# A change to a kernel

A Trainium2 kernel in Tile. Each change is traced through the code before it is run; then its result is given, and at the end why.

## The inputs

From the reference program:

~~~python
D_MODEL = 1024
BATCH = 1
SEQ = 1024
DEPTH = 2
N_MIXERS = 2
N_POOL_LAYERS = (DEPTH + 1) // 2
N_GDN_LAYERS = DEPTH // 2
PLE_DIM = 256
D_FF = 4 * D_MODEL
POOL_WINDOWS = (2, 4, 8, 16)
N_POOL_GROUPS = len(POOL_WINDOWS)
POOL_GROUP = D_MODEL // N_POOL_GROUPS
GDN_HEADS = 8
GDN_HEAD_DIM = 128
GDN_KEY_DIM = GDN_HEADS * GDN_HEAD_DIM
GDN_VAL_DIM = GDN_HEADS * GDN_HEAD_DIM
GDN_CONV_DIM = 2 * GDN_KEY_DIM + GDN_VAL_DIM
GDN_IN_DIM = GDN_CONV_DIM + GDN_VAL_DIM + 2 * GDN_HEADS
CONV_WIDTH = 4
CHUNK = 64
DEEPNORM_ALPHA = (2.0 * DEPTH) ** 0.25
DEEPNORM_BETA = (8.0 * DEPTH) ** -0.25
LN_EPS = 1e-5
RMS_EPS = 1e-6
L2_EPS = 1e-6
kernel_name = "pool_gdn_deepnorm_hybrid"
_drawn_inputs = setup_inputs
def setup_inputs(seed: int = 0) -> dict:
    key = jax.random.key(seed)
    ks = jax.random.split(key, 20)
    f32 = jnp.float32
    nrm = lambda k, s: jax.random.normal(k, s, f32)
    dt = jnp.exp(jax.random.uniform(ks[9], (N_GDN_LAYERS, GDN_HEADS), f32,
                                    math.log(1e-3), math.log(1e-1)))
    return {
        "x": nrm(ks[0], (BATCH, SEQ, D_MODEL)),
        "p": nrm(ks[1], (DEPTH, BATCH, SEQ, PLE_DIM)),
        "ln_gain": 1.0 + 0.02 * nrm(ks[2], (DEPTH, 2, D_MODEL)),
        "ln_bias": 0.02 * nrm(ks[3], (DEPTH, 2, D_MODEL)),
        "pool_w": nrm(ks[4], (N_POOL_LAYERS, N_POOL_GROUPS, POOL_GROUP, POOL_GROUP)) * (POOL_GROUP ** -0.5) * DEEPNORM_BETA,
        "pool_b": 0.02 * nrm(ks[5], (N_POOL_LAYERS, N_POOL_GROUPS, POOL_GROUP)),
        "pool_scale": 1.0 + 0.1 * nrm(ks[6], (N_POOL_LAYERS, D_MODEL)),
        "gdn_w_in": nrm(ks[7], (N_GDN_LAYERS, D_MODEL, GDN_IN_DIM)) * (D_MODEL ** -0.5),
        "gdn_conv": nrm(ks[8], (N_GDN_LAYERS, CONV_WIDTH, GDN_CONV_DIM)) * (CONV_WIDTH ** -0.5),
        "gdn_a_log": jnp.log(jax.random.uniform(ks[10], (N_GDN_LAYERS, GDN_HEADS), f32, 1.0, 16.0)),
        "gdn_dt_bias": dt + jnp.log(-jnp.expm1(-dt)),
        "gdn_norm_w": 1.0 + 0.02 * nrm(ks[11], (N_GDN_LAYERS, GDN_HEAD_DIM)),
        "gdn_w_out": nrm(ks[12], (N_GDN_LAYERS, GDN_VAL_DIM, D_MODEL)) * (GDN_VAL_DIM ** -0.5) * DEEPNORM_BETA,
        "mlp_w1": nrm(ks[13], (DEPTH, D_MODEL, D_FF)) * (D_MODEL ** -0.5),
        "mlp_w2": nrm(ks[14], (DEPTH, D_FF, D_MODEL)) * (D_FF ** -0.5) * DEEPNORM_BETA,
        "ple_gate_w": nrm(ks[15], (DEPTH, D_MODEL, D_MODEL)) * (D_MODEL ** -0.5),
        "ple_gate_b": 0.02 * nrm(ks[16], (DEPTH, D_MODEL)),
        "ple_proj": nrm(ks[17], (DEPTH, PLE_DIM, D_MODEL)) * (PLE_DIM ** -0.5),
    }
def setup_inputs(seed=0):
    import zlib
    import numpy as np
    out = dict(_drawn_inputs(seed))
    spreads = {}
    factors = {'pool_b': 3.969, 'gdn_a_log': 2.749, 'gdn_norm_w': 8.0, 'ple_gate_b': 8.0}
    for name, (base, spread) in spreads.items():
        noise = np.random.default_rng([zlib.crc32(name.encode()), seed]).standard_normal(out[name].shape)
        drawn = base * np.exp(spread * noise) if base else spread * noise
        out[name] = __import__('jax').numpy.asarray(drawn.astype(out[name].dtype))
    for name, factor in factors.items():
        out[name] = (out[name] * factor).astype(out[name].dtype)
    return out
~~~

## The kernel

This version passes the check below.

~~~python
from contextlib import ExitStack
import concourse.bass as bass
import concourse.tile as tile
from concourse import mybir
from concourse._compat import with_exitstack
F32 = mybir.dt.float32
F32R = mybir.dt.float32r
BF16 = mybir.dt.bfloat16
I32 = mybir.dt.int32
AF = mybir.ActivationFunctionType
ALU = mybir.AluOpType
AX = mybir.AxisListType
P = 128
S = 1024
D = 1024
H = 8
WINDOWS = (2, 4, 8, 16)
ALPHA = 4.0 ** 0.25
LN_EPS = 1e-5
RMS_EPS = 1e-6
L2_EPS = 1e-6
RSQRT_SEED = 1597463007.0
ROW_GATE_B = 8
ROW_POOL_B = 10
ROW_POOL_S = 11
@with_exitstack
def trunk(ctx: ExitStack, tc: tile.TileContext, io: dict):
    nc = tc.nc
    V, A, G, T = nc.vector, nc.scalar, nc.gpsimd, nc.tensor
    const = ctx.enter_context(tc.tile_pool(name="const", bufs=1))
    big = ctx.enter_context(tc.tile_pool(name="big", bufs=10))
    wsm = ctx.enter_context(tc.tile_pool(name="wsm", bufs=2))
    rawp = ctx.enter_context(tc.tile_pool(name="rawp", bufs=3))
    tmp = ctx.enter_context(tc.tile_pool(name="tmp", bufs=6))
    psum = ctx.enter_context(tc.tile_pool(name="psum", bufs=8, space=bass.MemoryType.PSUM))
    dram = ctx.enter_context(tc.tile_pool(name="dram", bufs=1, space=bass.MemoryType.DRAM))
    uid = [0]
    def nm(s):
        uid[0] += 1
        return f"{s}_{uid[0]}"
    def new_big(dt, s):
        return big.tile([P, 4096], dt, tag="big", name=nm(s))
    def new_ps():
        return psum.tile([P, 512], F32, tag="ps", name=nm("ps"))
    def new_tmp(dt=F32, s="tmp"):
        return tmp.tile([P, 512], dt, tag="tmp", name=nm(s))
    def new_raw():
        return rawp.tile([P, 1024], F32, tag="raw", name=nm("raw"))
    h4 = lambda ap: ap.rearrange("p (h c) -> p h c", h=4)
    ps4 = lambda: h4(new_ps())
    def split(hi, lo, src):
        A.copy(hi, src)
        V.tensor_tensor(lo, src, hi.bitcast(F32), ALU.subtract)
    def mm3(ps, lh, ll, rh, rl, first, last):
        T.matmul(ps, lh, rh, start=first, stop=False)
        T.matmul(ps, lh, rl, start=False, stop=False)
        T.matmul(ps, ll, rh, start=False, stop=last)
    def load_wsm(src):
        raw = new_raw()
        nc.sync.dma_start(raw, src)
        wh = wsm.tile([P, 8, P], F32R, tag="wh", name=nm("wh"))
        wl = wsm.tile([P, 8, P], F32R, tag="wl", name=nm("wl"))
        split(wh, wl, raw.rearrange("p (k c) -> p k c", k=8))
        return wh, wl
    def load_bc(pool, row):
        t = pool.tile([P, D], F32, tag="bc", name=nm("bc"))
        nc.sync.dma_start(t, io["rows"][row].partition_broadcast(P))
        return t
    def rsqrt(y, v, t):
        V.tensor_scalar(y.bitcast(I32), v.bitcast(I32), -0.5, RSQRT_SEED, ALU.mult, ALU.add)
        for _ in range(3):
            V.tensor_tensor(t, y, y, ALU.mult)
            V.scalar_tensor_tensor(t, t, -0.5, v, ALU.mult, ALU.mult)
            V.scalar_tensor_tensor(y, t, 1.5, y, ALU.add, ALU.mult)
    def new_stats():
        st = const.tile([P, 8, 16], F32, tag="lnsm", name=nm("lnsm"), bufs=2)
        return lambda t: st[:, t, :]
    def layer_norm(y, sm, g, b, root, out=None):
        nmu, ss, v, hv, r, t = (sm[:, i:i + 1] for i in range(2, 8))
        V.tensor_scalar(nmu, sm[:, 0:1], sm[:, 1:2], -1.0 / D, ALU.add, ALU.mult)
        junk = tmp.tile([P, D], BF16, tag="tmp", name=nm("junk"))
        A.activation(junk, y, AF.Square, bias=nmu, accum_out=ss)
        w = y if out is None else new_raw()
        V.scalar_tensor_tensor(w, y, nmu, g, ALU.add, ALU.mult)
        V.tensor_scalar(v, ss, 1.0 / D, LN_EPS, ALU.mult, ALU.add)
        if root:
            A.activation(r, v, AF.Sqrt)
            V.tensor_scalar(hv, v, -0.5, None, ALU.mult)
            V.reciprocal(r, r)
        else:
            V.tensor_scalar(hv, v, -0.5, None, ALU.mult)
            V.tensor_scalar(r.bitcast(I32), v.bitcast(I32), -0.5, RSQRT_SEED, ALU.mult, ALU.add)
        for _ in range(1 if root else 3):
            V.scalar_tensor_tensor(t, r, hv, r, ALU.mult, ALU.mult)
            V.scalar_tensor_tensor(r, t, 1.5, r, ALU.add, ALU.mult)
        if out is None:
            V.scalar_tensor_tensor(y, w, r, b, ALU.mult, ALU.add)
            return
        for nh in range(2):
            c = cols(nh)
            V.scalar_tensor_tensor(y[:, c], w[:, c], r, b[:, c], ALU.mult, ALU.add)
            nc.sync.dma_start(out[:, c], y[:, c])
    def transpose_split(y, x, t):
        xh, xl, o = x[0][t // 4], x[1][t // 4], (t % 4) * P
        pss = [ps4() for _ in range(2)]
        for q in range(2):
            for j in range(4):
                k = 4 * q + j
                T.transpose(pss[q][:, j, :], y[:, k * P:(k + 1) * P], ident)
        dst = [(z[:, 4 * q:4 * q + 4, o:o + P]) for z in (xh, xl) for q in range(2)]
        for q in range(2):
            A.copy(dst[q], pss[q])
        for q in range(2):
            V.tensor_tensor(dst[2 + q], pss[q], dst[q].bitcast(F32), ALU.subtract)
    def new_acc():
        a = [new_big(F32, "acc").rearrange("p (t c) -> p t c", t=4) for _ in range(2)]
        return lambda t: a[t // 4][:, t % 4, :]
    def new_xT():
        k8 = lambda s: new_big(F32R, s).rearrange("p (k c) -> p k c", k=8)
        return [k8("xh"), k8("xh")], [k8("xl"), k8("xl")]
    def new_wk():
        k8 = lambda s: new_big(F32R, s).rearrange("p (k c) -> p k c", k=8)
        return k8("wkh"), k8("wkl")
    def load_w_half(wk, src, nh):
        for kk in range(4):
            raw = new_raw().rearrange("p (k c) -> p k c", k=2)
            nc.sync.dma_start(
                raw, src[kk * 256:(kk + 1) * 256, nh * 512:(nh + 1) * 512].rearrange("(k p) c -> p k c", p=P))
            split(wk[0][:, 2 * kk:2 * kk + 2, :], wk[1][:, 2 * kk:2 * kk + 2, :], raw)
    def cols(nh):
        return slice(nh * 512, (nh + 1) * 512)
    def gate_logits(x, wk, gb, t, nh):
        xh, xl, o = x[0][t // 4], x[1][t // 4], (t % 4) * P
        pg = new_ps()
        for k in range(8):
            mm3(pg, xh[:, k, o:o + P], xl[:, k, o:o + P], wk[0][:, k, :], wk[1][:, k, :], k == 0, k == 7)
        s = new_tmp()
        V.tensor_tensor(s, pg, gb[:, cols(nh)], ALU.add)
        A.activation(s, s, AF.Sigmoid)
        return s
    def embed_unit(i, p, w, t, nh):
        ps = new_ps()
        for k in range(2):
            mm3(ps, p[0][:, k, :], p[1][:, k, :], w[0][:, k, :], w[1][:, k, :], k == 0, k == 1)
        s = new_tmp()
        A.copy(s, ps)
        nc.scalar.dma_start(pp_d[i, nh, t], s)
    def embed0():
        pT, ple = (new_big(F32R, s).rearrange("p (z k c) -> p z k c", z=2, k=2) for s in ("pT", "ple"))
        def load(dst, src, c):
            raw = new_raw().rearrange("p (k c) -> p k c", k=2)
            nc.sync.dma_start(raw, src[:, c].rearrange("(k p) c -> p k c", p=P))
            split(dst[:, 0, :, c], dst[:, 1, :, c], raw)
        def unit(t, nh):
            o = slice(t * P, (t + 1) * P)
            embed_unit(0, [pT[:, z, :, o] for z in range(2)], [ple[:, z, :, cols(nh)] for z in range(2)], t, nh)
        loads = [lambda d=d, s=s, c=c: load(d, s, cols(c)) for c in range(2) for d, s in ((ple, io["ple"][0]), (pT, io["pT"][0]))]
        return loads, [lambda t=t, nh=nh: unit(t, nh) for h in range(2) for nh in range(2) for t in range(4 * h, 4 * h + 4)]
    def embed1(pool):
        w, nxt = {}, {}
        def load_w(nh):
            w[nh] = [pool.tile([P, 2, 512], F32R, tag=s, name=nm(s)) for s in ("plh", "pll")]
            raw = new_raw().rearrange("p (k c) -> p k c", k=2)
            nc.sync.dma_start(raw, io["ple"][1][:, cols(nh)].rearrange("(k p) c -> p k c", p=P))
            split(*w[nh], raw)
        def load_p(t, nh):
            raw = new_tmp(F32, "praw").rearrange("p (z k c) -> p z k c", z=2, k=2)
            hl = new_tmp(F32R, "phl").rearrange("p (z k c) -> p z k c", z=2, k=2)
            nc.sync.dma_start(raw[:, 0], io["pT"][1][:, t * P:(t + 1) * P].rearrange("(k p) c -> p k c", p=P))
            split(hl[:, 0], hl[:, 1], raw[:, 0])
            nxt[t, nh] = hl[:, 0], hl[:, 1]
        def unit(t, nh):
            embed_unit(1, nxt.pop((t, nh)), w[nh], t, nh)
            if t < 7:
                load_p(t + 1, nh)
            elif not nh:
                load_w(1)
                load_p(0, 1)
        load_w(0)
        load_p(0, 0)
        return [lambda t=t, nh=nh: unit(t, nh) for nh in range(2) for t in range(8)]
    def gate_apply(i, acc, s, t, nh):
        pp = new_raw()[:, 0:512]
        nc.sync.dma_start(pp, pp_d[i, nh, t])
        V.tensor_tensor(s, s, pp, ALU.mult)
        a = acc(t)[:, cols(nh)]
        V.scalar_tensor_tensor(a, a, ALPHA, s, ALU.mult, ALU.add)
    def gate(i, x, acc, wk, gb, early, pending):
        done = dict(early)
        for t in range(8):
            if t not in done:
                done[t] = gate_logits(x, wk, gb, t, 0)
            if pending and t:
                pending.pop(0)()
            gate_apply(i, acc, done.pop(t), t, 0)
        while pending:
            pending.pop(0)()
        load_w_half(wk, io["gate"][i], 1)
        for t in range(8):
            s = gate_logits(x, wk, gb, t, 1)
            gate_apply(i, acc, s, t, 1)
    def mlp(i, x, acc, g2, b2, finish=None, lag=0, out=None):
        xh, xl = x
        stats = new_stats()
        left = []
        for b in range(8):
            w2h, w2l, hh, hl = (new_big(F32R, s).rearrange("p (f c) -> p f c", f=4)
                                for s in ("w2h", "w2l", "hh", "hl"))
            for f in range(4):
                wh, wl = load_wsm(io["w1"][i, 4 * b + f])
                raw = new_raw()
                r0 = (4 * b + f) * P
                nc.sync.dma_start(raw, io["w2"][i, r0:r0 + P, :])
                split(w2h[:, f, :], w2l[:, f, :], raw)
                for hf in range(2):
                    ps = new_ps()
                    for k in range(8):
                        mm3(ps, wh[:, k, :], wl[:, k, :], xh[hf][:, k, :], xl[hf][:, k, :], k == 0, k == 7)
                    s = new_tmp()
                    A.activation(s, ps, AF.Relu)
                    V.tensor_tensor(s, s, s, ALU.mult)
                    split(hh[:, f, cols(hf)], hl[:, f, cols(hf)], s)
            for t in range(8):
                for nh in range(2):
                    ps = new_ps()
                    for f in range(4):
                        mm3(ps, hh[:, f, t * P:(t + 1) * P], hl[:, f, t * P:(t + 1) * P],
                            w2h[:, f, cols(nh)], w2l[:, f, cols(nh)], f == 0, f == 3)
                    a = acc(t)[:, cols(nh)]
                    if b < 7:
                        V.tensor_tensor(a, ps, a, ALU.add)
                    else:
                        V.scalar_tensor_tensor(a, ps, 1.0, a, ALU.mult, ALU.add, accum_out=stats(t)[:, nh:nh + 1])
                if b == 7:
                    layer_norm(acc(t), stats(t), g2, b2, True, None if out is None else out[t * P:(t + 1) * P, :])
                    if finish:
                        left.append(lambda t=t: finish(t))
                    if len(left) > lag:
                        left.pop(0)()
        return left
    x2_d = dram.tile([S, D], F32, name="x2_d")
    sz_d = dram.tile([H, P, S], F32, name="sz_d")
    dt_d = dram.tile([8, 2, P, 512], F32, name="dt_d")
    pp_d = dram.tile([2, 2, 8, P, 512], F32, name="pp_d")
    ad_d = dram.tile([2, H, 8, 64, 64], F32, name="ad_d")
    a21_d = dram.tile([H, 8, 64, 64], F32, name="a21_d")
    t_d = dram.tile([H, 8, 64, 64], F32, name="t_d")
    xd_d = dram.tile([2, H, 8, 64, 64], F32, name="xd_d")
    identr = const.tile([P, P], F32R, name="identr")
    ident = identr.bitcast(F32)
    def layer0(pool):
        pload, pp = embed0()
        for f in pload[0:2]:
            f()
        nxt = load_wsm(io["xTt"][0])
        stage = new_big(F32, "stage")
        praw = stage[:, 0:2048].rearrange("p (g k c) -> p g k c", g=4, k=2)
        nc.sync.dma_start(praw, io["pool_w"].rearrange("g (k p) c -> p g k c", p=P))
        psc = load_bc(pool, ROW_POOL_S)
        braw = stage[:, 2048:3584]
        nc.sync.dma_start(braw, io["band"].rearrange("p a c -> p (a c)"))
        craw = stage[:, 3584:3840].rearrange("p (a c) -> p a c", a=2)
        nc.sync.dma_start(craw, io["cmats"][:, 0:7:6, :])
        pbr = pool.tile([P, D], F32, tag="bc", name="pbr")
        G.memset(pbr, 0.0)
        nc.sync.dma_start(pbr[0:1, :], io["rows"][ROW_POOL_B:ROW_POOL_B + 1, :])
        nc.sync.dma_start(pbr[32:33, :], io["rows"][ROW_POOL_B:ROW_POOL_B + 1, :])
        pwt = new_big(F32R, "pwt").rearrange("p (z g k c) -> p z g k c", z=2, g=4, k=2)
        zt = new_big(F32R, "zt").rearrange("p (a z c) -> p a z c", a=2, z=2)
        for g in range(4):
            V.tensor_tensor(praw[:, g], praw[:, g], psc[:, g * 256:(g + 1) * 256].unsqueeze(1).broadcast_to([P, 2, 256]),
                            ALU.mult)
            split(pwt[:, 0, g], pwt[:, 1, g], praw[:, g])
        band = pool.tile([P, 8, P], F32R, tag="band", name="band", bufs=1)
        A.copy(band, braw[:, 0:1024].rearrange("p (a c) -> p a c", a=8))
        b0h, b0l = new_tmp(F32R, "b0h"), new_tmp(F32R, "b0l")
        split(b0h, b0l, braw[:, 1024:1536])
        b0h, b0l = h4(b0h), h4(b0l)
        V.tensor_tensor(pbr, pbr, psc, ALU.mult)
        bias = pool.tile([P, D], F32R, tag="bc", name="bias")
        A.copy(bias, pbr)
        V.tensor_tensor(bias[32:64, :], pbr[32:64, :], bias[32:64, :].bitcast(F32), ALU.subtract)
        ones2 = const.tile([P, P], F32R, tag="ones2", name="ones2")
        V.tensor_copy(ones2, craw[:, 1])
        V.tensor_copy(identr, craw[:, 0])
        acc = new_acc()
        for f in pp[0:4]:
            f()
        del pload[0:2], pp[0:4]
        x1 = [], []
        wk = None
        stats = new_stats()
        early = []
        g1 = b1 = gb = None
        for step in range(11):
            if step == 1:
                g1, b1 = load_bc(pool, 0), load_bc(pool, 4)
            t = step - 1
            if 0 <= t < 8:
                zh, zl = zt[:, t % 2, 0, :], zt[:, t % 2, 1, :]
                vh, vl = zt[:, 1 - t % 2, 0, :], zt[:, 1 - t % 2, 1, :]
                for nh in range(2):
                    ps = new_ps()
                    for gg in range(2):
                        g = 2 * nh + gg
                        c = slice(g * 256, (g + 1) * 256)
                        o = ps[:, gg * 256:(gg + 1) * 256]
                        if t == 0:
                            mm3(o, b0h[:, g, :], b0l[:, g, :], zh[:, c], zl[:, c], True, False)
                        else:
                            T.matmul(o, band[:, g, :], zh[:, c], start=True, stop=False)
                            T.matmul(o, band[:, g, :], zl[:, c], start=False, stop=False)
                            T.matmul(o, band[:, 4 + g, :], vh[:, c], start=False, stop=False)
                            T.matmul(o, band[:, 4 + g, :], vl[:, c], start=False, stop=False)
                        T.matmul(o, ones2, bias[:, c], start=False, stop=True)
                    a = acc(t)[:, cols(nh)]
                    V.scalar_tensor_tensor(a, a, ALPHA, ps, ALU.mult, ALU.add, accum_out=stats(t)[:, nh:nh + 1])
                layer_norm(acc(t), stats(t), g1, b1, t < 4)
            t = step
            if t < 8:
                xh, xl = nxt
                nc.sync.dma_start(acc(t), io["x"][t * P:(t + 1) * P, :])
                if t < 7:
                    nxt = load_wsm(io["xTt"][t + 1])
                zh, zl = zt[:, t % 2, 0, :], zt[:, t % 2, 1, :]
                for nh in range(2):
                    ps = new_ps()
                    for gg in range(2):
                        g = 2 * nh + gg
                        for k in range(2):
                            mm3(ps[:, gg * 256:(gg + 1) * 256], xh[:, 2 * g + k, :], xl[:, 2 * g + k, :],
                                pwt[:, 0, g, k, :], pwt[:, 1, g, k, :], k == 0, k == 1)
                    split(zh[:, cols(nh)], zl[:, cols(nh)], ps)
            if step < 2:
                pload.pop(0)()
            for _ in range((0, 2, 4, 2, 2, 2, 0)[min(step, 6)]):
                pp.pop(0)()
            if step == 3:
                wk = new_wk()
                load_w_half(wk, io["gate"][0], 0)
                gb = load_bc(pool, ROW_GATE_B)
            t = step - 3
            if 0 <= t < 8:
                if t % 4 == 0:
                    for z, s in zip(x1, ("xh", "xl")):
                        z.append(new_big(F32R, s).rearrange("p (k c) -> p k c", k=8))
                transpose_split(acc(t), x1, t)
            t = step - 5
            if 0 <= t < 4:
                early.append((t, gate_logits(x1, wk, gb, t, 0)))
        g2, b2 = load_bc(pool, 1), load_bc(pool, 5)
        gate(0, x1, acc, wk, gb, early, [])
        x2 = new_xT()
        def finish(t):
            nc.sync.dma_start(x2_d[t * P:(t + 1) * P, :], acc(t))
            transpose_split(acc(t), x2, t)
        return x2, mlp(0, x1, acc, g2, b2, finish, 2)
    with tc.tile_pool(name="l0", bufs=4) as pool:
        x2, left = layer0(pool)
    def sm(pool, s, dt=F32):
        return pool.tile([P, 64], dt, tag=s, name=nm(s))
    def bc4(ap):
        return ap.unsqueeze(2).broadcast_to([P, 4, P])
    def chunk(tiles, n, h):
        return tiles[n // 4][:, h, (n % 4) * P:(n % 4 + 1) * P]
    def project(gd, pool, x2, left, heads, g, ex, ahead):
        xh, xl = x2
        raw = new_raw().rearrange("p (a c) -> p a c", a=8)[:, 0:5, :]
        nc.sync.dma_start(raw, io["cmats"][:, 1:6, :])
        cr = pool.tile([P, 5, P], F32R, name="cr")
        V.tensor_copy(cr, raw)
        um, lm, ones, _, fold = (cr[:, a].bitcast(F32) for a in range(5))
        lmr, negr = cr[:, 1], cr[:, 3]
        cw = pool.tile([P, 24, 4], F32, name="cw")
        nc.sync.dma_start(cw, io["conv"])
        nw = pool.tile([P, 1], F32, name="nw")
        nc.sync.dma_start(nw, io["norm_w"])
        hr = pool.tile([P, 2, 64], F32, name="hr")
        nc.sync.dma_start(hr, io["hrow"].partition_broadcast(P))
        halo = pool.tile([P, 24, 3], F32, name="halo")
        ba = pool.tile([P, S], F32, tag="u", name="ba")
        for s in ("beta", "ea", "g", "gl", "kn", "rk", "rt", "qn"):
            g[s] = sm(pool, s)
        for s in ("vs", "ca", "rs", "rs2"):
            g[s] = sm(gd, s)
        ghr = sm(pool, "gh", F32R)
        esuf = ex[:, 1, :]
        v3 = lambda t: t.rearrange("p (n h) -> p n h", n=8)
        def gates():
            pst = new_ps().rearrange("p (n c) -> p n c", n=8)
            for n in range(8):
                T.matmul(pst[:, n, :], ba[:, n * P:(n + 1) * P], fold[:, 0:64], start=True, stop=True)
            z, e, s1, s2, q = (g[s] for s in ("kn", "rk", "rt", "ca", "qn"))
            beta, ea = g["beta"], g["ea"]
            V.tensor_tensor(v3(z), pst[:, :, 0:8], v3(hr[:, 1, :]), ALU.add)
            V.tensor_scalar(v3(beta), pst[:, :, 32:40], -1.0, 80.0, ALU.mult, ALU.min)
            V.scalar_tensor_tensor(e, z, -1.0, z, ALU.mult, ALU.min)
            A.activation(e, e, AF.Exp)
            A.activation(beta, beta, AF.Exp)
            A.activation(ea, hr[:, 0, :], AF.Exp)
            V.tensor_scalar(s1, e, 2.0, None, ALU.add)
            V.reciprocal(s1, s1)
            V.tensor_tensor(s1, s1, e, ALU.mult)
            V.tensor_tensor(s2, s1, s1, ALU.mult)
            V.tensor_scalar(q, s2, 1.0 / 17.0, None, ALU.mult)
            for c in (15, 13, 11, 9, 7, 5, 3):
                V.scalar_tensor_tensor(q, q, 1.0 / c, s2, ALU.add, ALU.mult)
            V.scalar_tensor_tensor(q, q, 1.0, s1, ALU.add, ALU.mult)
            V.tensor_scalar(z, z, 0.0, None, ALU.max)
            V.scalar_tensor_tensor(z, q, 2.0, z, ALU.mult, ALU.add)
            V.scalar_tensor_tensor(g["g"], ea, -1.0, z, ALU.mult, ALU.mult)
            V.tensor_copy(ghr, g["g"])
            V.tensor_tensor(g["gl"], g["g"], ghr.bitcast(F32), ALU.subtract)
            V.tensor_scalar(beta, beta, 1.0, None, ALU.add)
            V.reciprocal(beta, beta)
        def sums():
            psx = new_ps()[:, 0:192].rearrange("p (a c) -> p a c", a=3)
            for a, m in enumerate((um, lm, ones)):
                T.matmul(psx[:, a, :], m, g["g"], start=True, stop=True)
            A.activation(ex, psx, AF.Exp)
        dec = [new_big(F32, "dec").rearrange("p (n c) -> p n c", n=8) for _ in range(2)]
        masked = {}
        def decay_rhs(gi, n):
            rh, rl = new_tmp(F32R, "dh"), new_tmp(F32R, "dl")
            c = n * 8 + gi * 4
            m4 = um.unsqueeze(1).broadcast_to([P, 4, P])
            V.tensor_tensor(h4(rh), m4, bc4(ghr.bitcast(F32)[:, c:c + 4]), ALU.mult)
            V.tensor_tensor(h4(rl), m4, bc4(g["gl"][:, c:c + 4]), ALU.mult)
            masked[gi, n] = rh, rl
        def decay(gi, n):
            rh, rl = masked.pop((gi, n))
            ps = new_ps()
            T.matmul(ps, lmr, rh, start=True, stop=False)
            T.matmul(ps, lmr, rl, start=False, stop=False)
            T.matmul(h4(ps), identr, negr.unsqueeze(1).broadcast_to([P, 4, P]), start=False, stop=True)
            A.activation(dec[gi][:, n, :], ps, AF.Exp)
            nc.sync.dma_start(dt_d[n, gi], dec[gi][:, n, :])
        def norm2(tiles, out, h, half):
            ps = ps4()
            for j in range(4):
                T.transpose(ps[:, j, :], chunk(tiles, half * 4 + j, h), ident)
            s = h4(new_tmp())
            if out is g["kn"]:
                A.activation(s, ps, AF.Square)
                V.tensor_reduce(v3(out)[:, half * 4:half * 4 + 4, h], s, AX.X, ALU.add)
                return
            for j in range(4):
                c = (half * 4 + j) * 8 + h
                A.activation(s[:, j, :], ps[:, j, :], AF.Square, accum_out=out[:, c:c + 1])
        def scales(h0, h1):
            c = slice(h0, h1)
            kn, rk, rt, ca, beta, vs = (v3(g[s])[:, :, c] for s in ("kn", "rk", "rt", "ca", "beta", "vs"))
            V.tensor_scalar(kn, kn, L2_EPS, None, ALU.add)
            rsqrt(rk, kn, rt)
            V.tensor_tensor(vs, kn, rk, ALU.mult)
            V.tensor_tensor(rt, rk, rk, ALU.mult)
            V.scalar_tensor_tensor(ca, beta, -1.0, rt, ALU.mult, ALU.mult)
            V.tensor_tensor(v3(esuf)[:, :, c], v3(esuf)[:, :, c], ca, ALU.mult)
        def couple(h, half):
            ps = ps4()
            at = h4(new_tmp(F32, "at"))
            for j in range(4):
                kc = chunk(K, half * 4 + j, h)
                T.matmul(ps[:, j, :], kc, kc, start=True, stop=True)
            for j in range(4):
                n = half * 4 + j
                c = n * 8 + h
                V.scalar_tensor_tensor(at[:, j, :], ps[:, j, :], g["ca"][:, c:c + 1],
                                       dec[h // 4][:, n, h % 4 * P:(h % 4 + 1) * P], ALU.mult, ALU.mult)
            ns = slice(half * 4, half * 4 + 4)
            for b in range(2):
                r = slice(b * 64, b * 64 + 64)
                nc.sync.dma_start(ad_d[b, h, ns].rearrange("n i j -> i n j"), at[r, :, r])
            nc.sync.dma_start(a21_d[h, ns].rearrange("n i j -> i n j"), at[0:64, :, 64:128])
        lanes = {}
        def lanes_load():
            L = new_big(F32, "L").rearrange("p (i j) -> p i j", i=64)
            nc.sync.dma_start(L, ad_d.rearrange("b h n i j -> (b h n) i j"))
            lanes["L"] = L
        def substitute(m):
            L = lanes["L"]
            u = pool.tile([P, 1024], F32, tag="u", name=nm("u"))
            w = 63 - m
            parts, o = [], 0
            for a, b in ((0, m // 2), (m // 2, m)):
                if b > a:
                    n = (b - a) * w
                    parts.append((a, b, u[:, o:o + n].rearrange("p (i j) -> p i j", j=w)))
                    o += n
            for a, b, v in parts:
                shape = [P, b - a, w]
                V.tensor_tensor(v, L[:, a:b, m:m + 1].broadcast_to(shape), L[:, m:m + 1, m + 1:64].broadcast_to(shape), ALU.mult)
            for a, b, v in parts:
                V.tensor_tensor(L[:, a:b, m + 1:64], L[:, a:b, m + 1:64], v, ALU.add)
        def lanes_store():
            L = lanes["L"]
            V.memset(L.rearrange("p i j -> p (i j)")[:, 0:4096:65], 1.0)
            nc.sync.dma_start(xd_d.rearrange("b h n i j -> (b h n) i j"), L)
            lt = new_big(F32, "Lt").rearrange("p (i j) -> p i j", i=64)
            A.copy(lt[0:64], L[0:64].rearrange("p i j -> p j i"))
            nc.sync.dma_start(t_d.rearrange("h n i j -> (h n) i j"), lt[0:64])
        def q_scales():
            qn, rs, rs2 = g["qn"], g["rs"], g["rs2"]
            V.tensor_scalar(qn, qn, L2_EPS, None, ALU.add)
            rsqrt(rs, qn, g["rt"])
            V.tensor_scalar(rs, rs, 128.0 ** -0.5, None, ALU.mult)
            V.tensor_tensor(rs2, rs, rs, ALU.mult)
            V.tensor_scalar(rs2, rs2, 1.0 / 128.0, None, ALU.mult)
        def head_tile(s, hf):
            if (s, hf) not in heads:
                heads[s, hf] = new_big(F32, s).rearrange("p (h c) -> p h c", h=8)
            return heads[s, hf]
        def conv_a(s, h, j, hf, ps):
            xin = pool.tile([P, 516], F32, tag="xin", name=nm("xin"), bufs=2)
            y = head_tile(s, hf)[:, h, :]
            if hf:
                G.tensor_copy(xin[:, 0:3], halo[:, j, :])
            else:
                G.memset(xin[:, 0:3], 0.0)
            A.copy(xin[:, 3:515], ps)
            A.activation(y, ps, AF.Copy, scale=cw[:, j, 3:4])
            if not hf:
                G.tensor_copy(halo[:, j, :], xin[:, 512:515])
            for c in (2, 1, 0):
                V.scalar_tensor_tensor(y, xin[:, c:c + 512], cw[:, j, c:c + 1], y, ALU.mult, ALU.add)
            return lambda: A.activation(y, y, AF.Silu)
        def z_out(h, hf, ps):
            sg = new_tmp()
            A.activation(sg, ps, AF.Silu)
            A.activation(sg, sg, AF.Copy, scale=nw[:, 0:1])
            nc.sync.dma_start(sz_d[h, :, cols(hf)], sg)
        units = [("ba", 0, 0), ("K", 0, 0), ("ba", 0, 1), ("K", 0, 1)]
        units += [("K", h, hf) for h in range(1, 8) for hf in range(2)]
        units += [("Q", h, hf) for h in range(8) for hf in range(2)]
        units += [("z", h, hf) for h in range(8) for hf in range(2)]
        units += [("V", h, hf) for hf in range(2) for h in range(8)]
        jof = {"ba": 32, "K": 8, "Q": 0, "z": 24, "V": 16}
        side = {}
        def at(u, f, *a):
            side.setdefault(u, []).append(lambda: f(*a))
        for k, f in enumerate(left):
            at(k, f)
        at(3, gates)
        at(5, sums)
        todo = [(gi, n) for gi in range(2) for n in range(8)]
        for k, (gi, n) in enumerate(todo):
            u = (5, 6, 8, 10, 11, 13, 15, 16)[k // 2]
            at(u, decay_rhs, gi, n)
            at(u + 1, decay, gi, n)
        K = [head_tile("K", 0), head_tile("K", 1)]
        for k in range(16):
            at(3 + k, lambda k=k: norm2(K, g["kn"], k // 2, k % 2))
        for h0, h1, u in ((0, 4, 11), (4, 6, 15), (6, 8, 18)):
            at(u, scales, h0, h1)
        for k, u in enumerate((12, 12, 13, 13, 14, 14, 15, 15, 16, 17, 16, 18, 19, 19, 19, 19)):
            at(u, couple, k // 2, k % 2)
        at(20, lanes_load)
        m, room = 62, 0.0
        for u in range(22, 58):
            room += 2.2 if u < 34 else 4.2 if u < 50 else 1.5
            while m > 0 and (room > 0 or u == 57):
                at(u, substitute, m)
                room -= 0.4 + 2.1e-3 * m * (63 - m)
                m -= 1
        at(58, lanes_store)
        for k in range(16):
            at(36 + k, lambda k=k: norm2([heads["Q", 0], heads["Q", 1]], g["qn"], k // 2, k % 2))
        for u, f in ahead:
            at(u, f)
        w = {}
        def load_ba():
            raw = new_raw().rearrange("p (k c) -> p k c", k=8)
            nc.sync.dma_start(raw.rearrange("p k c -> p (k c)"), io["w_in"][32])
            wb = wsm.tile([P, 8, P], F32R, tag="wh", name=nm("wb"))
            A.copy(wb[:, :, 0:64], raw[:, :, 0:64])
            V.tensor_tensor(wb[:, :, 64:128], raw[:, :, 64:128], wb[:, :, 0:64].bitcast(F32), ALU.subtract)
            return wb, None
        def weights(k):
            if k < len(units):
                s, h, hf = units[k]
                key = (s, h) if s != "V" else (s, h, hf)
                if key not in w:
                    w[key] = load_ba() if s == "ba" else load_wsm(io["w_in"][jof[s] + h])
                return w[key]
        fin = None
        for u, (s, h, hf) in enumerate(units):
            wh, wl = weights(u)
            weights(u + 1)
            ps = new_ps()
            for k in range(8):
                if s == "ba":
                    T.matmul(ps, wh[:, k, :], xh[hf][:, k, :], start=k == 0, stop=False)
                    T.matmul(ps, wh[:, k, :], xl[hf][:, k, :], start=False, stop=k == 7)
                else:
                    mm3(ps, wh[:, k, :], wl[:, k, :], xh[hf][:, k, :], xl[hf][:, k, :], k == 0, k == 7)
            fin = None
            if s == "ba":
                A.copy(ba[:, cols(hf)], ps)
            elif s == "z":
                z_out(h, hf, ps)
            else:
                fin = conv_a(s, h, jof[s] + h, hf, ps)
            for f in side.get(u, []):
                f()
            if fin:
                fin()
        q_scales()
    def chain(gd, heads, g, ex):
        hc = lambda s, n, h: heads[s, n // 4][:, h, n % 4 * P:(n % 4 + 1) * P]
        eg, esuf, etot = ex[:, 0, :], ex[:, 1, :], ex[:, 2, :]
        oT = []
        pre = {}
        St = None
        groups = ((0, range(0, 4)), (1, range(4, 8)))
        g4 = lambda gi: slice(gi * 4, gi * 4 + 4)
        def load(n):
            if n:
                X = wsm.tile([P, 8, P], F32, tag="wh", name=nm("X"))
                szt = wsm.tile([P, 8, P], F32, tag="wl", name=nm("szt"))
            else:
                first = new_big(F32, "first").rearrange("p (a h c) -> p a h c", a=4, h=8)
                X, szt = first[:, 0], first[:, 1]
            G.memset(X[64:128, :, 0:64], 0.0)
            nc.sync.dma_start(X[0:64, :, 0:64], xd_d[0, :, n].rearrange("h i j -> i h j"))
            nc.sync.dma_start(X[64:128, :, 64:128], xd_d[1, :, n].rearrange("h i j -> i h j"))
            nc.sync.dma_start(X[0:64, :, 64:128], a21_d[:, n].rearrange("h i j -> i h j"))
            t11 = gd.tile([64, 8, 64], F32, tag="t11", name=nm("t11"), bufs=2)
            nc.sync.dma_start(t11, t_d[:, n].rearrange("h i j -> i h j"))
            nc.sync.dma_start(szt, sz_d[:, :, n * P:(n + 1) * P].rearrange("h d t -> d h t"))
            dt = new_raw().rearrange("p (g c) -> p g c", g=2)
            nc.sync.dma_start(dt, dt_d[n].rearrange("g p c -> p g c"))
            dts = [h4(dt[:, gi, :]) for gi in range(2)]
            ctr = new_big(F32, "ctr").rearrange("p (a h c) -> p a h c", a=8, h=4)
            pre[n] = dict(X=X, szt=szt, t11=t11, dt=dts, c=ctr)
        def merge_a(n):
            d = pre[n]
            pw = new_ps().rearrange("p (h c) -> p h c", h=8)
            for h in range(8):
                T.matmul(pw[64:128, h, :], d["X"][0:64, h, 64:128], d["t11"][:, h, :], start=True, stop=True)
            d["wt"] = new_tmp(F32, "wt").rearrange("p (h c) -> p h c", h=8)
            A.copy(d["wt"][64:128], pw[64:128])
        def merge_b(n):
            d = pre[n]
            px = new_ps().rearrange("p (h c) -> p h c", h=8)
            for h in range(8):
                T.matmul(px[0:64, h, :], d["wt"][64:128, h, :], d["X"][64:128, h, 64:128], start=True, stop=True)
            A.copy(d["X"][0:64, :, 64:128], px[0:64])
        def kq(n, gi):
            d = pre[n]
            pq = ps4()
            for j, h in enumerate(groups[gi][1]):
                T.matmul(pq[:, j, :], hc("K", n, h), hc("Q", n, h), start=True, stop=True)
            for j in range(4):
                c = n * 8 + gi * 4 + j
                dt = d["dt"][gi][:, j, :]
                V.scalar_tensor_tensor(dt, pq[:, j, :], g["ca"][:, c:c + 1], dt, ALU.mult, ALU.mult)
        def kv(n, gi):
            d = pre[n]
            c0 = n * 8 + gi * 4
            pk, pv = ps4(), ps4()
            for j, h in enumerate(groups[gi][1]):
                T.transpose(pk[:, j, :], hc("K", n, h), ident)
            for j, h in enumerate(groups[gi][1]):
                T.transpose(pv[:, j, :], hc("V", n, h), ident)
            for j in range(4):
                A.activation(d["c"][:, gi, j], pk[:, j], AF.Copy, scale=esuf[:, c0 + j:c0 + j + 1])
            V.scalar_tensor_tensor(d["c"][:, 2 + gi], pv, 1.0 if n else -1.0, bc4(g["vs"][:, c0:c0 + 4]), ALU.mult, ALU.mult)
        def state_in(n, gi):
            if not n:
                return
            d, c0 = pre[n], n * 8 + gi * 4
            pk, pq = ps4(), ps4()
            for j, h in enumerate(groups[gi][1]):
                T.matmul(pk[:, j, :], hc("K", n, h), St[:, h, :], start=True, stop=True)
            rp = d["c"][:, 2 + gi]
            for j in range(4):
                V.scalar_tensor_tensor(rp[:, j], pk[:, j], eg[:, c0 + j:c0 + j + 1], rp[:, j], ALU.mult, ALU.subtract)
            for j, h in enumerate(groups[gi][1]):
                T.matmul(pq[:, j, :], hc("Q", n, h), St[:, h, :], start=True, stop=True)
            V.tensor_tensor(d["c"][:, 6 + gi], pq, bc4(eg[:, c0:c0 + 4]), ALU.mult)
        def solve(n, gi):
            d = pre[n]
            pv = ps4()
            for j, h in enumerate(groups[gi][1]):
                T.matmul(pv[:, j, :], d["X"][:, h, :], d["c"][:, 2 + gi, j], start=True, stop=True)
            A.copy(d["c"][:, 4 + gi], pv)
        def state_out(n, gi):
            if n == 7:
                return
            d, c0 = pre[n], n * 8 + gi * 4
            pS = ps4()
            for j, h in enumerate(groups[gi][1]):
                T.matmul(pS[:, j, :], d["c"][:, gi, j], d["c"][:, 4 + gi, j], start=True, stop=True)
            if not n:
                A.copy(St[:, g4(gi), :], pS)
                return
            for j, h in enumerate(groups[gi][1]):
                V.scalar_tensor_tensor(St[:, h, :], St[:, h, :], etot[:, c0 + j:c0 + j + 1], pS[:, j],
                                       ALU.mult, ALU.add)
        def output(n, gi):
            d = pre[n]
            po = ps4()
            o = d["c"][:, 6 + gi]
            for j in range(4):
                T.matmul(po[:, j, :], d["dt"][gi][:, j, :], d["c"][:, 4 + gi, j], start=True, stop=True)
            if n:
                V.tensor_tensor(o, o, po, ALU.add)
            else:
                A.copy(o, po)
        def norm(n):
            d = pre[n]
            f = d["f"] = gd.tile([P, 32], F32, tag="f", name=nm("f"), bufs=2)
            ss, ms, r, t = (f[:, 8 * a:8 * a + 8] for a in range(4))
            junk = new_tmp(F32, "junk")
            for gi in range(2):
                for j in range(4):
                    A.activation(junk[:, 0:P], d["c"][:, 6 + gi, j], AF.Square, accum_out=ss[:, gi * 4 + j:gi * 4 + j + 1])
            c = slice(n * 8, n * 8 + 8)
            V.tensor_tensor(ms, ss, g["rs2"][:, c], ALU.mult)
            V.tensor_scalar(ms, ms, RMS_EPS, None, ALU.add)
            rsqrt(r, ms, t)
            V.tensor_tensor(r, r, g["rs"][:, c], ALU.mult)
        def turn(n, gi):
            d = pre[n]
            o = d["c"][:, 6 + gi]
            for j in range(4):
                c = 16 + gi * 4 + j
                A.activation(o[:, j], o[:, j], AF.Copy, scale=d["f"][:, c:c + 1])
            if gi == 0 and n % 4 == 0:
                oT.append(new_big(F32, "oT").rearrange("p (h c) -> p h c", h=8))
            pt = ps4()
            for j in range(4):
                T.transpose(pt[:, j, :], d["c"][:, 6 + gi, j], ident)
            V.tensor_tensor(oT[n // 4][:, g4(gi), (n % 4) * P:(n % 4 + 1) * P], pt, d["szt"][:, g4(gi), :], ALU.mult)
        def both(f, n):
            if 0 <= n < 8:
                f(n, 0)
                f(n, 1)
        late = {}
        def prepare():
            both(kq, 0)
            merge_a(0)
            both(kv, 0)
            merge_b(0)
        def run(pool, stats):
            nonlocal St
            St = pool.tile([P, 8, P], F32, tag="S", name="St")
            fill = []
            pp = embed1(pool)
            for n in range(8):
                both(state_in, n)
                if n:
                    pp.pop(0)()
                if n < 7:
                    load(n + 1)
                    merge_a(n + 1)
                if n == 7:
                    fill.pop(0)()
                both(solve, n)
                both(kq, n + 1)
                if 2 <= n < 5:
                    pp.pop(0)()
                both(state_out, n)
                if n == 7:
                    fill.pop(0)()
                both(output, n)
                both(turn, n - 1)
                if n < 7:
                    merge_b(n + 1)
                both(kv, n + 1)
                norm(n)
                if n == 6:
                    for t in range(8):
                        nc.sync.dma_start(acc(t), x2_d[t * P:(t + 1) * P, :])
                if n == 5:
                    wk = new_wk()
                    load_w_half(wk, io["w_out"], 0)
                    acc = new_acc()
                    fill = [lambda t=t: mix_out(oT, wk, acc, stats, t, 0) for t in range(8)]
            for k, f in enumerate(fill):
                if k == 2:
                    both(turn, 7)
                f()
                if pp:
                    pp.pop(0)()
            return oT, wk, acc
        return lambda: load(0), prepare, run
    def mix_out(oT, wk, acc, stats, t, nh):
        if nh == 0 and t in (1, 3):
            oh, ol = (rawp.tile([P, 8, P], F32R, tag="raw", name=nm(s)) for s in ("oh", "ol"))
        else:
            oh = wsm.tile([P, 8, P], F32R, tag="wh", name=nm("oh"))
            ol = wsm.tile([P, 8, P], F32R, tag="wl", name=nm("ol"))
        split(oh, ol, oT[t // 4][:, :, (t % 4) * P:(t % 4 + 1) * P])
        ps = new_ps()
        for k in range(8):
            mm3(ps, oh[:, k, :], ol[:, k, :], wk[0][:, k, :], wk[1][:, k, :], k == 0, k == 7)
        a = acc(t)[:, cols(nh)]
        V.scalar_tensor_tensor(a, a, ALPHA, ps, ALU.mult, ALU.add, accum_out=stats(t)[:, nh:nh + 1])
    with tc.tile_pool(name="gd", bufs=1) as gd:
        heads, g = {}, {}
        ex = gd.tile([P, 3, 64], F32, name="ex")
        load0, prepare, run = chain(gd, heads, g, ex)
        with tc.tile_pool(name="gdp", bufs=1) as pool:
            project(gd, pool, x2, left, heads, g, ex, [(64, load0), (65, prepare)])
        with tc.tile_pool(name="gdc", bufs=1) as pool:
            stats = new_stats()
            oT, wk, acc = run(pool, stats)
    with tc.tile_pool(name="l1", bufs=4) as pool:
        g1, b1 = load_bc(pool, 2), load_bc(pool, 6)
        x3 = new_xT()
        left = []
        load_w_half(wk, io["w_out"], 1)
        for t in range(8):
            mix_out(oT, wk, acc, stats, t, 1)
            layer_norm(acc(t), stats(t), g1, b1, True)
            left.append(lambda t=t: transpose_split(acc(t), x3, t))
            if len(left) > 3:
                left.pop(0)()
        gb = load_bc(pool, ROW_GATE_B + 1)
        load_w_half(wk, io["gate"][1], 0)
        g2, b2 = load_bc(pool, 3), load_bc(pool, 7)
        gate(1, x3, acc, wk, gb, [], left)
        mlp(1, x3, acc, g2, b2, out=io["out"])
def _layout(i):
    import numpy as np
    f = np.float32
    i = {k: np.asarray(v) for k, v in i.items()}
    a = {}
    x = i["x"].reshape(S, D)
    a["x"] = x
    a["xTt"] = x.reshape(8, P, 8, P).transpose(0, 3, 2, 1)
    a["pT"] = i["p"].reshape(2, S, 256).transpose(0, 2, 1)
    a["rows"] = np.concatenate([
        i["ln_gain"].reshape(4, D), i["ln_bias"].reshape(4, D), i["ple_gate_b"].reshape(2, D),
        i["pool_b"].reshape(1, D), i["pool_scale"].reshape(1, D)], axis=0)
    a["pool_w"] = i["pool_w"].reshape(4, 256, 256)
    w = i["gdn_w_in"].reshape(D, 4112)
    ba = np.zeros((D, P), f)
    ba[:, 0:8] = w[:, 4104:4112]
    ba[:, 32:40] = w[:, 4096:4104]
    ba[:, 64:128] = ba[:, 0:64]
    w = np.concatenate([w[:, 0:4096], ba], axis=1)
    a["w_in"] = w.reshape(8, P, 33, P).transpose(2, 1, 0, 3)
    a["conv"] = i["gdn_conv"].reshape(4, 24, P).transpose(2, 1, 0)
    a["hrow"] = np.concatenate([np.tile(i["gdn_a_log"].reshape(1, 8), (1, 8)),
                                np.tile(i["gdn_dt_bias"].reshape(1, 8), (1, 8))], axis=0)
    a["norm_w"] = i["gdn_norm_w"].reshape(P, 1)
    a["w_out"] = i["gdn_w_out"].reshape(D, D)
    a["w1"] = i["mlp_w1"].reshape(2, 8, P, 32, P).transpose(0, 3, 2, 1, 4)
    a["w2"] = i["mlp_w2"]
    a["gate"] = i["ple_gate_w"]
    a["ple"] = i["ple_proj"]
    k = np.arange(P)
    le = (k[:, None] <= k[None, :])
    gt = (k[:, None] > k[None, :])
    eye = np.eye(P)
    fold = np.concatenate([eye[:, 0:64] + eye[:, 64:128], eye[:, 0:64]], axis=1)
    two = np.zeros((P, P))
    two[0], two[32] = 1.0, 1.0
    a["cmats"] = np.stack([eye, le, gt, np.ones((P, P)), np.where(gt, -32768.0, 0.0),
                           fold, two], axis=1).astype(f)
    d = k[None, :] - k[:, None]
    cur = [np.where((d >= 0) & (d < w), 1.0 / w, 0.0) - eye for w in WINDOWS]
    prev = [np.where(d + P < w, 1.0 / w, 0.0) for w in WINDOWS]
    first = [np.where((d >= 0) & (d < w), 1.0 / np.minimum(k[None, :] + 1.0, w), 0.0) - eye for w in WINDOWS]
    a["band"] = np.stack(cur + prev + first, axis=1).astype(f)
    return {n: np.ascontiguousarray(v) for n, v in a.items()}
def kernel(**inputs):
    import concourse.bacc as _bacc
    import concourse.tile as _tile
    from concourse.bass_utils import run_bass_kernel_spmd as _run
    arrays = _layout(inputs)
    nc = _bacc.Bacc("TRN2", target_bir_lowering=False, num_devices=1, dynamic_dma_scratch_size=1024)
    io = {n: nc.dram_tensor(f"in_{n}", a.shape, F32, kind="ExternalInput").ap() for n, a in arrays.items()}
    io["out"] = nc.dram_tensor("out_0_dram", (S, D), F32, kind="ExternalOutput").ap()
    with _tile.TileContext(nc) as tc:
        trunk(tc, io)
    r = _run(nc, [{f"in_{n}": a for n, a in arrays.items()}], core_ids=[0])
    return r.results[0]["out_0_dram"].reshape(1, S, D)
~~~

## The check

Each version is built for the chip and then run in the instruction-level simulator with its race detector on. The run must end, and the outputs must be finite and agree with the reference within bounds. A version can fail by a data race, a semaphore race, a deadlock, NaN or inf, wrong values, a read of memory that it has not written, or a refusal by the build. The simulator fills memory that was never written with NaN and refuses most reads of bytes that still belong to an earlier tile. Tile gives a tile its slot at its first write; tiles of one tag take their slots in the order in which the code first writes them, while other ready work may be reordered; a deadlock over slots is found when the kernel is built. The race detector takes semaphore waits and drains, with what follows from them, as order. Queue order serves between TensorE's matmuls and transposes, except in the row-tile case below; on another engine it does not order a compute instruction's write after an earlier compute instruction's read, whatever the distance. It also counts as data races, when nothing orders them, two engines on one PSUM bank and 32-partition quadrant, reads included; two matmuls from different row tiles of one tiling mode into one bank and quadrant; and two Pool instructions in which different Q7 cores both read or both write the same 16 partitions, the cores being counted from each operand's start partition. A wait on an engine's compute instruction covers its earlier compute instructions. Most reads of SBUF or PSUM bytes last written under another tensor's name are refused, padding included.

## Change 1, to the kernel above

~~~diff
--- before.py
+++ after.py
@@ -529,8 +529,8 @@
             A.activation(sg, ps, AF.Silu)
             A.activation(sg, sg, AF.Copy, scale=nw[:, 0:1])
             nc.sync.dma_start(sz_d[h, :, cols(hf)], sg)
-        units = [("ba", 0, 0), ("K", 0, 0), ("ba", 0, 1), ("K", 0, 1)]
-        units += [("K", h, hf) for h in range(1, 8) for hf in range(2)]
+        units = [("ba", 0, 0), ("K", 0, 0), ("K", 1, 0), ("ba", 0, 1), ("K", 0, 1), ("K", 1, 1)]
+        units += [("K", h, hf) for h in range(2, 8) for hf in range(2)]
         units += [("Q", h, hf) for h in range(8) for hf in range(2)]
         units += [("z", h, hf) for h in range(8) for hf in range(2)]
         units += [("V", h, hf) for hf in range(2) for h in range(8)]
@@ -540,16 +540,16 @@
             side.setdefault(u, []).append(lambda: f(*a))
         for k, f in enumerate(left):
             at(k, f)
-        at(3, gates)
-        at(5, sums)
+        at(4, gates)
+        at(6, sums)
         todo = [(gi, n) for gi in range(2) for n in range(8)]
         for k, (gi, n) in enumerate(todo):
-            u = (5, 6, 8, 10, 11, 13, 15, 16)[k // 2]
+            u = (6, 7, 8, 10, 11, 13, 15, 16)[k // 2]
             at(u, decay_rhs, gi, n)
             at(u + 1, decay, gi, n)
         K = [head_tile("K", 0), head_tile("K", 1)]
         for k in range(16):
-            at(3 + k, lambda k=k: norm2(K, g["kn"], k // 2, k % 2))
+            at(max(3 + k, 5), lambda k=k: norm2(K, g["kn"], k // 2, k % 2))
         for h0, h1, u in ((0, 4, 11), (4, 6, 15), (6, 8, 18)):
             at(u, scales, h0, h1)
         for k, u in enumerate((12, 12, 13, 13, 14, 14, 15, 15, 16, 17, 16, 18, 19, 19, 19, 19)):
~~~

### Trace

1. The diff, hunk by hunk.
   - Hunk 1 alters `units`. The head becomes ba/0, K0/0, K1/0, ba/1, K0/1, K1/1, then K2 to K7. Touched: unit indices, the `w` cache, `wsm` tags `wh` and `wl` (2 slots each), and tag `ps` (8 slots).
   - Hunk 2 moves `gates` from 3 to 4 and `sums` from 5 to 6. The first two pairs of `decay_rhs` move to 6 and 7, with their `decay` calls at 7 and 8. `norm2` runs at `max(3 + k, 5)`. Touched: `tmp`, `ps`, `g[...]` and `dec`.

2. Readers of `ba` and the gates. `A.copy(ba[:, cols(hf)], ps)` runs at u=0 and now at u=3. `gates` at u=4 reads all eight 128-column blocks, so both halves are written. `gates` uses `kn` as scratch `z`, while `norm2` writes `kn` from u=5 on. That closes.

3. `norm2` against its units. For h of 2 or more, K h/hf is unit 2+2h+hf = 2+k. Its `fin()` ends that unit, and `norm2` k runs at 3+k.
   - k=0 at u=5 reads K0/0 from u=1, and k=1 at u=5 reads K0/1 from u=4.
   - k=2 at u=5 reads K1/0 from u=2.
   - k=3 at u=6 reads K1/1, whose Silu comes last in u=5.
   - k=15 at u=18 reads K7/1 from unit 17, and `scales(6, 8)` is registered later at 18.
   Every read has its writer first.

4. Decay. At u=6 `sums` is registered before `decay_rhs(0,0)` and `(0,1)`. At u=7 the list is decay, decay, rhs, rhs, so at most four masked `tmp` tiles of six stand at once. `couple(0,1)` at 12 needs n=4 to 7, and the last of these decays is at 11. No trouble there.

5. Do the weight tiles still fit their slots? `weights` keeps one handle per key: `key = (s, h) if s != "V"`. Both ba units therefore read one tile, and so do both units of each K head. `load_ba` takes `wsm.tile(... tag="wh")`. `load_wsm` takes one `wh` and one `wl`. The pool is `bufs=2`, and neither call overrides it.

6. The old order by hand.
   - u=0 loads ba (wh slot A) and `weights(1)` loads K0 (wh slot B).
   - u=1 and u=2 find their keys cached.
   - u=3 is K0/1, and `weights(4)` loads K1. Slot A was last read by ba/1 at u=2, so it frees without anything later. The third `wh` write has a slot.

7. The new order by hand.
   - u=0: ba in slot A, K0 in slot B.
   - u=1: `weights(2)` asks for ("K",1), which is absent, so `load_wsm` makes a third `wh` tile. Its first write is `A.copy(hi, src)` in `split`.
   - Slot A is still wanted by ba/1 at u=3: `T.matmul(ps, wh[:, k, :], xh[hf][:, k, :], ...)`.
   - Slot B is still wanted by K0/1 at u=4.
   Neither tile has made its last access. `wl` is no obstacle: it holds K0 and K1 in two slots.

8. Can the scheduler escape by running ba/1 before K1/0? The operands would allow it: ba/1 needs only slot A and x2. But its output is a fresh `new_ps()` of tag `ps`, and so is that of K1/0. Tiles of one tag are first written in code order, so the `ps` of u=3 cannot be first written before the `ps` of u=2. The first write of the latter is a matmul reading K1's `wh`. K0/1 at u=4 stands behind the same `ps` order, so slot B gives no way out.

9. The cycle: K1 `wh` write → release of ba or K0 → matmuls of u=3 or u=4 → first write of `ps` for u=2 → K1 `wh` write. Eight PSUM slots do not help, since order blocks and not count. The remaining `left` closures at u=0 and u=1 touch `ps` and x2 but no `wsm` tile. The `wh` tiles of `mlp` have already had their last readers, so they add neither slots nor blockage.

10. Other places, briefly. K1/0 uses its own `halo` column j=9, filled at u=2 and read at u=5. `xin` tiles are consumed within their unit. x2 columns 512 to 1023 are finished by the left closures at u=0 and u=1, before u=3. Tile sizes do not grow.

11. Weighing: the dataflow of the moved side work holds, but three `wh` tiles must live at once in two slots, on every schedule. The build should meet this cycle over slots before any value is computed. The forecast is a deadlock.

Verdict before the run: it deadlocks (chance of passing: 3 in 100).

### Result

The version deadlocked.

~~~text
DeadlockException: Deadlock detected!
Tile wh_663_5891 (needed by I-5893, InstTensorCopy from kernel.py::52) is waiting for a slot of tag 'wh' of pool 'wsm' (bufs=2); all of that tag's slots are held by wb_655_5847, wh_657_5852.
Tile raw_718_6311 (needed by I-6312, InstDMACopy from kernel.py::60) is waiting for a slot of tag 'raw' of pool 'rawp' (bufs=3); all of that tag's slots are held by raw_662_5889, raw_675_6064, raw_695_6182.
If the tiles on a line above must be live at the same time, raise bufs= for their tag or give some of them another tag.
  line 877, in kernel: with _tile.TileContext(nc) as tc:
~~~

## Trying a fix

Steps 5 to 9 found this cycle. wh_663_5891 is K1's `wh`, written at kernel.py::52 in `split`; wb_655_5847 is the ba tile and wh_657_5852 is K0's, the two holders under bufs=2. The raw line follows: raw_662_5889 is K1's source. ba needs another slot, and `rawp` already has one of equal size.

~~~diff
--- before.py
+++ after.py
@@ -572,5 +572,5 @@
             raw = new_raw().rearrange("p (k c) -> p k c", k=8)
             nc.sync.dma_start(raw.rearrange("p k c -> p (k c)"), io["w_in"][32])
-            wb = wsm.tile([P, 8, P], F32R, tag="wh", name=nm("wb"))
+            wb = rawp.tile([P, 8, P], F32R, tag="raw", name=nm("wb"))
             A.copy(wb[:, :, 0:64], raw[:, :, 0:64])
             V.tensor_tensor(wb[:, :, 64:128], raw[:, :, 64:128], wb[:, :, 0:64].bitcast(F32), ALU.subtract)
~~~

K0 and K1 now fill the two `wh` slots, and K2, loaded at u=5, follows K0's last matmul at u=4. The ba tile holds one of three `raw` slots until u=3; the sources of K0 and K1 pass through the other two, and K2's comes later. Both tiles take 4096 bytes per partition, so no pool grows. `mix_out` already puts F32R tiles there. The remaining risk is a fault in the moved side work that the deadlock hid. Chance of passing: 91 in 100.

The patched version passed the check.

The run confirms that the deadlock is gone and that the moved side work passes with it; the patched version was not run on a chip. The patch cures the fault and keeps the whole change, the new unit order included. What it gives up is room in `rawp`: one of three `raw` slots holds the ba tile until u=3, which leaves two for source loads until then. No other place needs mending.

## Why change 1 failed

The deciding rule is stated with the check: a tile gets its slot at its first write, and tiles of one tag are first written in code order. A slot that waits on a later unit's matmuls therefore stays taken while an earlier unit's `ps` is unwritten. Before the change, ba/1 at u=2 preceded the load of K1 at u=3, so the ba tile's last read already stood earlier in the code.

On a chip. The build stops while the instructions are being ordered, so no program exists and nothing reaches a chip.

The trace in hindsight. The forecast was right. Steps 5 to 9 decided it: one cached tile per key, two `wh` slots, ba and K0 both still to be read, and the `ps` order that blocks any escape.
Steps 2 to 4 hold as well: the patched version runs the moved `gates`, `sums`, `decay_rhs` and `norm2` calls as the change placed them, and passes.

To carry over. When units that share cached weight tiles are reordered and their outputs share one tag, count at each prefetch the tiles already loaded under the weight tag whose last use comes after the first use of the new tile. Together with the new tile they must fit in `bufs` of the weight tag. A tile whose last use comes before that first use can still free its slot in time.
